# A change to a kernel

A Trainium2 kernel in raw Bass for eight cores. Each change is traced through the code before it is run; then its result is given, and at the end why.

## The inputs

From the reference program:

~~~python
D_MODEL = 2048
BATCH = 8
SEQ = 4096
DEPTH = 1
DEC_BATCH = 16
DEC_SEQ = 2048
MIX_WIDTH = D_MODEL
HEAD_DIM = 128
ATTN_WIDTH = MIX_WIDTH // 2
N_HEADS = ATTN_WIDTH // HEAD_DIM
N_KV = 2
GROUP = N_HEADS // N_KV
KV_WIDTH = N_KV * HEAD_DIM
WINDOW = 128
BLOCK = 128
ROPE_THETA = 10000.0
GMLP_WIDTH = MIX_WIDTH - ATTN_WIDTH
GMLP_HEAD_DIM = 128
N_GMLP_HEADS = GMLP_WIDTH // GMLP_HEAD_DIM
CHUNK = 128
PLE_DIM = 256
EPS = 1e-6
IN_SPLITS = (
    ATTN_WIDTH,
    ATTN_WIDTH + KV_WIDTH,
    ATTN_WIDTH + 2 * KV_WIDTH,
    2 * ATTN_WIDTH + 2 * KV_WIDTH,
    2 * ATTN_WIDTH + 2 * KV_WIDTH + GMLP_WIDTH,
    2 * ATTN_WIDTH + 2 * KV_WIDTH + 2 * GMLP_WIDTH,
)
IN_WIDTH = 2 * ATTN_WIDTH + 2 * KV_WIDTH + 3 * GMLP_WIDTH
def setup_inputs(seed: int = 0) -> dict:
    key = jax.random.key(seed)
    ks = jax.random.split(key, 16)
    f = jnp.float32
    nrm = jax.random.normal
    return {
        "x_prompt": nrm(ks[0], (BATCH, SEQ, D_MODEL), f),
        "x_sample": nrm(ks[1], (DEC_BATCH, DEC_SEQ, D_MODEL), f),
        "p_prompt": nrm(ks[2], (DEPTH, BATCH, SEQ, PLE_DIM), f),
        "p_sample": nrm(ks[3], (DEPTH, DEC_BATCH, DEC_SEQ, PLE_DIM), f),
        "pre_norm_g": 1.0 + 0.05 * nrm(ks[4], (DEPTH, D_MODEL), f),
        "w_in": nrm(ks[5], (DEPTH, D_MODEL, IN_WIDTH), f) * D_MODEL ** -0.5,
        "attn_sink": 0.5 * nrm(ks[6], (DEPTH, N_HEADS), f),
        "gmlp_ln_g": 1.0 + 0.05 * nrm(ks[7], (DEPTH, GMLP_WIDTH), f),
        "gmlp_ln_b": 0.02 * nrm(ks[8], (DEPTH, GMLP_WIDTH), f),
        "gmlp_ws": nrm(ks[9], (DEPTH, N_GMLP_HEADS, CHUNK, CHUNK), f) * CHUNK ** -0.5,
        "gmlp_bs": 1.0 + 0.05 * nrm(ks[10], (DEPTH, N_GMLP_HEADS, CHUNK), f),
        "w_out": nrm(ks[11], (DEPTH, MIX_WIDTH, D_MODEL), f) * MIX_WIDTH ** -0.5,
        "post_norm_g": 1.0 + 0.05 * nrm(ks[12], (DEPTH, D_MODEL), f),
        "w_pe": nrm(ks[13], (DEPTH, PLE_DIM, D_MODEL), f) * PLE_DIM ** -0.5,
        "w_pg": nrm(ks[14], (DEPTH, D_MODEL, D_MODEL), f) * D_MODEL ** -0.5,
    }
~~~

## The kernel

This version passes the check below. Parts that the changes do not touch are left out, as marked.

~~~python
import math
from contextlib import ExitStack
import numpy as np
import concourse.bass as bass
import concourse.mybir as mybir
from concourse.bass_utils import run_bass_kernel_spmd
F32 = mybir.dt.float32
BF16 = mybir.dt.bfloat16
AF = mybir.ActivationFunctionType
ALU = mybir.AluOpType
AX = mybir.AxisListType
D = 2048
INW = 5632
NB = 4
# ... lines 15 to 21 stand in the diff
        self.passed = {}
    def wait_ge(self, sem, value):
        if value > self.passed.get(sem.name, 0):
            self.passed[sem.name] = value
            self.eng.wait_ge(sem, value)
def build(seqs, rows_a, rows_b):
    nc = bass.Bass("TRN2", target_bir_lowering=False)
    def din(name, shape):
        return nc.dram_tensor(name, shape, F32, kind="ExternalInput").ap()
    xin = {"a": din("xa", [rows_a, D]), "b": din("xb", [rows_b, D])}
    pin = {"a": din("pa", [rows_a, 256]), "b": din("pb", [rows_b, 256])}
    yout = {"a": nc.dram_tensor("ya", [rows_a, D], F32, kind="ExternalOutput").ap(),
            "b": nc.dram_tensor("yb", [rows_b, D], F32, kind="ExternalOutput").ap()}
# ... lines 35 to 38 left out
    pre_g = din("pre_g", [1, D])
# ... lines 40 to 46 left out
    win_s = nc.dram_tensor("win_s", [11, 128, 8192], BF16).ap()
    wout_s = nc.dram_tensor("wout_s", [4, 128, 8192], BF16).ap()
    wpg_s = nc.dram_tensor("wpg_s", [4, 128, 8192], BF16).ap()
    wpe_s = nc.dram_tensor("wpe_s", [4, 128, 1024], BF16).ap()
    with ExitStack() as st:
        st.enter_context(nc.allow_non_contiguous_dma(reason="tiny per-partition parameter loads"))
        def sb(name, shape, dt):
            return st.enter_context(nc.sbuf_tensor("sb_" + name, shape, dt))
        def sem(name):
            return st.enter_context(nc.semaphore(name))
        RBt = sb("RB", [128, 12288], BF16)
        hT = RBt[:, :].rearrange("p (k t) -> p k t", k=16)
        hb = sb("hb", [128, 2, 2048], BF16)
# ... lines 60 to 66 stand in the diff
        amT = XHt[:, :].bitcast(BF16).rearrange("p (k t) -> p k t", k=16)
        ys = sb("ys", [128, 4, 2048], F32)
        QTt = sb("QT", [128, 4096], BF16)
        qT = QTt[:, :].rearrange("p (h t) -> p h t", h=8)
# ... lines 71 to 78 stand in the diff
        x1T = GUt[:, :].rearrange("p (k t) -> p k t", k=16)
        NNt = sb("NN", [128, 4096], BF16)
# ... lines 81 to 87 stand in the diff
        ropeA = sb("ropeA", [128, 512], F32)
        ropeB = sb("ropeB", [128, 512], F32)
# ... lines 90 to 95 stand in the diff
        ident = sb("ident", [128, 128], BF16)
        ones = sb("ones", [128, 128], BF16)
        maskP = sb("maskP", [128, 128], BF16)
        maskN = sb("maskN", [128, 128], BF16)
        mf = sb("mf", [128, 128], F32)
# ... lines 101 to 115 stand in the diff
        C_SSQX, C_RX = 0, 6
        C_GSUM, C_GSSQ, C_GMEAN, C_GMSQ, C_GR = 12, 20, 24, 28, 32
        C_YSSQ, C_YT, C_YR = 36, 52, 56
        def col(c):
            return stt[:, c:c + 1]
        w_in_v = w_in.rearrange("(kc p) n -> p kc n", p=128)
        w_out_v = w_out.rearrange("(kc p) n -> p kc n", p=128)
        w_pg_v = w_pg.rearrange("(kc p) n -> p kc n", p=128)
        w_pe_v = w_pe.rearrange("(kc p) n -> p kc n", p=128)
        bank_full = [sem("bank_full%d" % i) for i in range(8)]
        bank_taken = [sem("bank_taken%d" % i) for i in range(8)]
        setup_in = sem("setup_in")
# ... lines 128 to 138 stand in the diff
        xr_in = [sem("xr_in%d" % i) for i in range(4)]
        cs_in = sem("cs_in")
# ... lines 141 to 145 left out
        x_rms = sem("x_rms")
        hb_done = sem("hb_done")
# ... lines 148 to 160 left out
        x1b_done = sem("x1b_done")
# ... lines 162 to 170 left out
        NT = len(tiles)
        KV0, ROPE0, MASK0 = [0], [0], [0]
# ... lines 173 to 181 left out
        def rope_slot(t, r):
            T = tiles[t]
            return r if r < T["nkv"] else T["hl"] + (r - T["nkv"]) % NB
        def rope_before(t, r):
            half = rope_slot(t, r) % 2
            n = ROPE0[t] + r - 1
            while n >= 0:
                u = max(i for i in range(NT) if ROPE0[i] <= n)
                if rope_slot(u, n - ROPE0[u]) % 2 == half:
# ... lines 191 to 193 left out
        def h_block(n):
            u = max(i for i in range(NT) if KV0[i] <= n)
            return u, n - KV0[u]
        def h_slots(t):
            done = {g: [] for g in range(17)}
            begun = {g: [] for g in range(17)}
            if t + 1 < NT:
                left, pend = list(range(tiles[t + 1]["nkv"])), []
                for g in range(0, 16, 2):
                    if len(pend) >= 2:
                        done[g].append(pend.pop(0))
                    if left:
                        begun[g].append(left.pop(0))
                        pend.append(begun[g][-1])
                done[16] = pend
                assert not left
            return done, begun
# ... lines 211 to 245 stand in the diff
            bank, use = PS[key]
            g.wait_ge(bank_full[bank], use + 1)
            return bank
# ... lines 249 to 251 left out
        PIECES = ["kv", "q0", "q1", "vg0", "vg1", "ga0", "ga1", "u0", "u1", "gg0", "gg1",
                  "w0", "w1", "w2", "w3", "pg0", "pg1", "pg2", "pg3"]
        NP = len(PIECES)
        def last_key(n):
            t, pi = divmod(n, NP)
            name = PIECES[pi]
            if name == "kv":
                return ("kv", t, tiles[t]["nkv"] - 1)
            if name[0] == "q":
                return ("q", t, int(name[1]), 3)
            if name[:2] == "vg":
                return ("vg", t, int(name[2]), 3)
            if name[0] == "w":
                return ("w", t, int(name[1]), 3)
            if name[:2] == "pg":
                return ("pga", t, int(name[2]), 3)
            return (name[:-1], t, 4 * int(name[-1]) + 3)
        @block.tensor
        def _(eng):
            g = Gate(eng)
            def take(key):
# ... lines 273 to 275 left out
                g.wait_ge(bank_taken[bank], use)
# ... lines 277 to 288 stand in the diff
                    ins = eng.transpose(out=psb[out_bank][:, c * 128:(c + 1) * 128], in_=src(c), identity=ident[:, :])
                ins.then_inc(bank_full[out_bank], 1)
            def h_transposes(t, s):
                i = (KV0[t] + s) % 2
                for half in range(2):
                    k = take(("h", t, s, half))
                    g.wait_ge(hb_done, KV0[t] + s + 1)
                    transposes(None, lambda c: hb[:, i, (half * 8 + c) * 128:(half * 8 + c + 1) * 128], 8, k)
# ... lines 297 to 301 left out
            def mm_tok(t, key, ws, slot):
# ... lines 303 to 305 left out
                for kc in range(16):
                    ins = eng.matmul(psum[k][:, :], lhsT=hT[:, kc, slot * 128:(slot + 1) * 128],
                                     rhs=wr[:, ws, kc * 512:(kc + 1) * 512], start=(kc == 0), stop=(kc == 15))
                ins.then_inc(bank_full[k], 1)
            def mm_feat(t, key, ws, cg):
                k = take(key)
                c0 = tiles[t]["hl"] * 128
                for kc in range(16):
                    ins = eng.matmul(psum[k][:, :], lhsT=wr[:, ws, kc * 512 + cg * 128:kc * 512 + (cg + 1) * 128],
                                     rhs=hT[:, kc, c0:c0 + 512], start=(kc == 0), stop=(kc == 15))
                ins.then_inc(bank_full[k], 1)
            def att_qk(t, ui):
                T = tiles[t]
                n, gr = ui % NB, ui // NB
# ... lines 320 to 329 left out
            def att_pv(t, ui):
                T = tiles[t]
                gr = ui // NB
                own, js = near(T, ui)
                k_o = take(("o", t, ui))
                g.wait_ge(masked, masks_up_to(t, ui))
# ... lines 336 to 359 left out
            for t, T in enumerate(tiles):
# ... lines 361 to 401 left out
                for i in range(4):
                    ws = weights(t, 11 + i)
                    for b in range(NB):
# ... lines 405 to 407 left out
                        for fc in range(16):
                            ins = eng.matmul(psum[k][:, :], lhsT=amT[:, fc, b * 128:(b + 1) * 128],
                                             rhs=wr[:, ws, fc * 512:(fc + 1) * 512], start=(fc == 0), stop=(fc == 15))
# ... lines 411 to 418 left out
                for b in range(NB):
# ... lines 420 to 426 stand in the diff
                    m = 4 * t + i
                    for b in range(NB):
                        k_a, k_b = take(("pga", t, i, b)), take(("pgb", t, i, b))
                        taken(g, ("x", t, b, 0))
                        taken(g, ("x", t, b, 1))
                        for kc in range(16):
                            ins = eng.matmul(psum[k_a][:, :], lhsT=x1T[:, kc, b * 128:(b + 1) * 128],
                                             rhs=wr[:, ws, kc * 512:(kc + 1) * 512], start=(kc == 0), stop=(kc == 15))
                        ins.then_inc(bank_full[k_a], 1)
                        g.wait_ge(wpe_in[m % 2], 16 * (m // 2 + 1))
                        taken(g, ("p", t))
                        for c in range(2):
                            ins = eng.matmul(psum[k_b][:, :], lhsT=pT[:, c, b * 128:(b + 1) * 128],
                                             rhs=wpe[:, m % 2, c * 512:(c + 1) * 512], start=(c == 0), stop=(c == 1))
# ... lines 441 to 446 left out
        def _(eng):
# ... lines 448 to 472 stand in the diff
                g.wait_ge(xh_in[i], 16 * (n // 2 + 1))
                if n >= 2:
                    filled(g, ("h", *h_block(n - 2), 1))
                if t > 0:
                    g.wait_ge(x1_done, 4 * t)
                eng.activation(out=hb[:, i, :], in_=xh[:, i, :], func=AF.Square,
# ... lines 479 to 486 stand in the diff
                if t > 0:
                    g.wait_ge(x1_done, 4 * t)
                out_of(key, eng.copy(out=hT[:, 0:8, s * 128:(s + 1) * 128],
                                     in_=psb[k][:, :].rearrange("p (c t) -> p c t", c=8)))
            def rope_out(t, r):
                T = tiles[t]
                key = ("rt", t, r)
                k = filled(g, key)
                if r < T["nkv"]:
                    nh, dst = 2, kT[:, :, r * 128:(r + 1) * 128]
                else:
                    gr, b = divmod(r - T["nkv"], 4)
                    nh, dst = 4, qT[:, 4 * gr:4 * gr + 4, b * 128:(b + 1) * 128]
                out_of(key, eng.copy(out=dst, in_=psb[k][:, 0:nh * 128].rearrange("p (h t) -> p h t", h=nh)))
            def exps(t, ui):
                T = tiles[t]
                own, js = near(T, ui)
# ... lines 504 to 510 stand in the diff
                    out_of(key, eng.activation(out=PT[:, ui % 2, jj, :], in_=psum[k][:, :], func=AF.Exp, scale=SCALE))
            g.wait_ge(setup_in, 16 * N_SETUP)
            eng.activation(out=esink[:, :], in_=esink[:, :], func=AF.Exp).then_inc(act_setup, 1)
            k = filled(g, "wsT")
            out_of("wsT", eng.copy(out=wsT[:, :, :].rearrange("p h q -> p (h q)"), in_=psb[k][:, :]))
# ... lines 516 to 539 stand in the diff
                        out_of(key, eng.activation(out=gv[:, b, half * 512:(half + 1) * 512], in_=psum[k][:, :],
                                                   func=AF.Gelu, accum_out=col(C_GSUM + 2 * b + half)))
                        if half == 0 and b == 0:
                            rope_out(t, nkv + 7)
                        if half == 1:
                            taken(g, ("vg", t, 0, b))
                            taken(g, ("vg", t, 1, b))
                            eng.activation(out=junk[:, :], in_=gv[:, b, :], func=AF.Square,
                                           accum_out=col(C_GSSQ + b)).then_inc(gv_ssq, 1)
# ... lines 549 to 551 left out
                hooks = {"ga0": [0, 1], "ga1": [2, 3], "u0": [4, 5], "u1": [6, 7], "gg0": [], "gg1": []}
# ... lines 553 to 560 stand in the diff
                        h = 4 * int(name[-1]) + cg
                        key = (name[:-1], t, h)
                        k = filled(g, key)
                        if name[:-1] == "ga":
                            out_of(key, eng.activation(out=gaT[:, h, :], in_=psum[k][:, :], func=AF.Silu))
                        elif name[:-1] == "u":
                            out_of(key, eng.activation(out=uT[:, h, :], in_=psum[k][:, :], func=AF.Gelu))
                        else:
                            n = 8 * t + h
                            if n >= 2:
                                g.wait_ge(gg_done, n - 1)
# ... lines 572 to 581 stand in the diff
                        if t > 0:
                            g.wait_ge(out_done[b], 16 * t)
                        k = filled(g, key)
                        eng.copy(out=ys[:, b, i * 512:(i + 1) * 512], in_=psum[k][:, :])
# ... lines 586 to 588 left out
                        out_of(key, eng.activation(out=junk[:, js * 512:(js + 1) * 512], in_=psum[k][:, :],
                                                   func=AF.Square, accum_out=col(C_YSSQ + 4 * b + i)))
                key = ("p", t)
                k = filled(g, key)
                filled(g, ("qk", t, 7, len(near(T, 7)[1]) - 1))
                out_of(key, eng.copy(out=pT.rearrange("p c t -> p (c t)"), in_=psb[k][:, :]))
# ... lines 595 to 597 left out
                def cast(b):
# ... lines 599 to 607 stand in the diff
                    if b + 1 < NB:
                        cast(b + 1)
                    for half in range(2):
                        key = ("x", t, b, half)
                        k = filled(g, key)
                        out_of(key, eng.copy(out=x1T[:, half * 8:half * 8 + 8, b * 128:(b + 1) * 128],
                                             in_=psb[k][:, :].rearrange("p (c t) -> p c t", c=8)))
                done, begun = h_slots(t)
                filled(g, ("sp", t, 3, 1))
                for i in range(4):
                    for b in range(NB):
                        n = 4 * i + b
                        key = ("pga", t, i, b)
                        k = filled(g, key)
                        if n >= 2:
                            taken(g, ("pgb", t, (n - 2) // 4, (n - 2) % 4))
# ... lines 624 to 631 left out
        def _(eng):
# ... lines 633 to 636 left out
            def step(ins):
                ins.then_inc(dve_step, 1)
# ... lines 639 to 663 stand in the diff
                eng.tensor_scalar(out=col(C_RX + s), in0=col(C_SSQX + s), scalar1=1.0 / D, scalar2=EPS,
# ... lines 665 to 670 stand in the diff
                out_of(key, eng.tensor_copy(out=hT[:, 8:16, s * 128:(s + 1) * 128],
                                            in_=psb[k][:, :].rearrange("p (c t) -> p c t", c=8)))
            def rope(t, r, key, nh, release):
                slot = rope_slot(t, r)
                w = nh * 128
                k = filled(g, key)
# ... lines 677 to 683 left out
                eng.tensor_tensor(out=av, in0=psv, in1=cosb.unsqueeze(1).unsqueeze(1).to_broadcast([128, nh, 2, 64]),
                                  op=ALU.mult)
                eng.tensor_tensor(out=bv[:, :, 0, :], in0=psv[:, :, 1, :],
                                  in1=sinb.unsqueeze(1).to_broadcast([128, nh, 64]), op=ALU.mult)
                ins = eng.tensor_tensor(out=bv[:, :, 1, :], in0=psv[:, :, 0, :],
                                        in1=sinb.unsqueeze(1).to_broadcast([128, nh, 64]), op=ALU.mult)
# ... lines 690 to 692 left out
            def att_out(t, ui):
                gr, n = ui // NB, ui % NB
                rs = ui % 2
# ... lines 696 to 703 left out
                key = ("o", t, ui)
                k_o = filled(g, key)
                after_step()
                out_of(key, eng.tensor_tensor(out=tmpA[:, rs, :], in0=psum[k_o][:, :], in1=Rr[:, rs, :], op=ALU.mult))
                taken(g, key)
                for h in range(4):
                    taken(g, ("ga", t, 4 * gr + h))
                eng.tensor_tensor(out=amT[:, 4 * gr:4 * gr + 4, n * 128:(n + 1) * 128],
                                  in0=tmpA[:, rs, :].rearrange("p (h q) -> p h q", h=4),
                                  in1=gaT[:, 4 * gr:4 * gr + 4, n * 128:(n + 1) * 128], op=ALU.mult).then_inc(am_att, 1)
            g.wait_ge(setup_in, 16 * N_SETUP)
            eng.tensor_copy(out=wsb, in_=wsf).then_inc(dve_setup, 1)
            for half in range(2):
                key = ("wsum", half)
                k = filled(g, key)
                for h4 in range(4):
                    h = 4 * half + h4
                    ins = eng.scalar_tensor_tensor(out=Bias[:, h, :], in0=psum[k][:, h4 * 128:(h4 + 1) * 128],
                                                   scalar=lnb[:, h:h + 1], in1=bs_bc[:, h * 128:(h + 1) * 128],
                                                   op0=ALU.mult, op1=ALU.add)
                out_of(key, ins)
            g.wait_ge(act_setup, 1)
# ... lines 726 to 750 stand in the diff
                gr_ = stt[:, C_GR:C_GR + 4]
# ... lines 752 to 755 left out
                step(eng.tensor_scalar(out=mean, in0=mean, scalar1=1.0 / 1024, scalar2=None, op0=ALU.mult))
                after_step()
                step(eng.tensor_tensor(out=msq, in0=mean, in1=mean, op=ALU.mult))
                after_step()
                step(eng.scalar_tensor_tensor(out=gr_, in0=gssq, scalar=1.0 / 1024, in1=msq, op0=ALU.mult, op1=ALU.subtract))
# ... lines 761 to 765 left out
                for b in range(NB):
                    eng.tensor_scalar(out=nn[:, b, :], in0=gv[:, b, :], scalar1=stt[:, C_GMEAN + b:C_GMEAN + b + 1],
                                      scalar2=stt[:, C_GR + b:C_GR + b + 1],
                                      op0=ALU.subtract, op1=ALU.mult).then_inc(nn_done, 1)
                hooks = {"ga0": [], "ga1": [0, 1], "u0": [2, 3], "u1": [4, 5], "gg0": [6, 7], "gg1": []}
# ... lines 771 to 778 stand in the diff
                        if name[:-1] == "gg":
# ... lines 780 to 782 left out
                            eng.tensor_tensor(out=uT[:, h, :], in0=uT[:, h, :], in1=sg[:, cg % 2, :],
                                              op=ALU.mult).then_inc(gg_done, 1)
                for b in range(NB):
                    for hq in range(2):
                        key = ("sp", t, b, hq)
                        rs = hq
                        k = filled(g, key)
                        for h in range(4):
                            hh = 4 * hq + h
                            ins = eng.scalar_tensor_tensor(out=tmpA[:, rs, h * 128:(h + 1) * 128],
                                                           in0=psum[k][:, h * 128:(h + 1) * 128], scalar=lng[:, hh:hh + 1],
                                                           in1=Bias[:, hh, :], op0=ALU.mult, op1=ALU.add)
# ... lines 795 to 797 left out
                        eng.tensor_tensor(out=amT[:, 8 + 4 * hq:8 + 4 * hq + 4, b * 128:(b + 1) * 128],
                                          in0=tmpA[:, rs, :].rearrange("p (h q) -> p h q", h=4),
                                          in1=uT[:, 4 * hq:4 * hq + 4, b * 128:(b + 1) * 128],
                                          op=ALU.mult).then_inc(am_sp, 1)
# ... lines 802 to 806 left out
                eng.tensor_scalar(out=yr, in0=yt, scalar1=1.0 / D, scalar2=EPS, op0=ALU.mult, op1=ALU.add).then_inc(y_var, 1)
# ... lines 808 to 810 left out
                for b in range(NB):
# ... lines 812 to 815 left out
                    eng.tensor_tensor(out=ys[:, b, :], in0=ys[:, b, :], in1=xrl[b], op=ALU.add).then_inc(x1_done, 1)
                done, begun = h_slots(t)
                for i in range(4):
                    for b in range(NB):
# ... lines 820 to 826 left out
                        g.wait_ge(x1b_done, 4 * t + 4)
# ... lines 828 to 836 left out
        def _(eng):
# ... lines 838 to 843 left out
            for (dst, sign, cmp) in ((ident, -1, ALU.is_equal), (maskP, -1, ALU.is_ge), (maskN, 1, ALU.is_ge)):
# ... lines 845 to 847 left out
                setup(eng.tensor_copy(out=dst[:, :], in_=mf[:, :]))
            setup(eng.memset(ones[:, :], 1.0))
            def rope_add(t, r, key, nh):
# ... lines 851 to 856 left out
                if before is not None:
                    filled(g, ("rt", *before))
                else:
                    filled(g, "wsT")
                taken(g, key)
# ... lines 862 to 874 stand in the diff
                            m = maskP if s < own else maskN
                            taken(g, ("qk", t, ui, jj))
# ... lines 877 to 884 stand in the diff
            def load_cs(t):
                T = tiles[t]
# ... lines 887 to 891 left out
            def load_xh(t, s):
                T = tiles[t]
                n = KV0[t] + s
                if t > 0:
                    filled(g, ("w", t - 1, 3, 3))
                if n >= 2:
                    g.wait_ge(hb_done, n - 1)
                eng.dma_start(out=xh[:, n % 2, :], in_=xin[T["which"]][rows(T, s - T["hl"]), :]).then_inc(xh_in[n % 2], 16)
            def load_piece(n):
# ... lines 901 to 954 stand in the diff
            load(wsf, ws_d.rearrange("h p q -> p h q"))
# ... lines 956 to 968 stand in the diff
                        filled(g, ("h", t, T["nkv"] - 1, 1))
# ... lines 970 to 983 stand in the diff
                            for s in begun[4 * i + b]:
# ... lines 985 to 987 left out
                            if i == 3:
                                g.wait_ge(y_out, 16 * t + 12 + b + 1)
                                eng.dma_start(out=yout[T["which"]][rows(T, b), :], in_=ys[:, b, :]).then_inc(out_done[b], 16)
# ... lines 991 to 997 stand in the diff
    return np.concatenate([np.cos(ang), np.sin(ang)], axis=1).astype(np.float32)
_NC_CACHE = {}
def _weights_map(pre_norm_g, w_in, attn_sink, gmlp_ln_g, gmlp_ln_b, gmlp_ws, gmlp_bs, w_out, post_norm_g, w_pe, w_pg):
    c = np.ascontiguousarray
    return {
        "w_in": c(w_in[0]), "w_out": c(w_out[0]), "w_pg": c(w_pg[0]), "w_pe": c(w_pe[0]),
        "pre_g": c(pre_norm_g[0:1]), "post_g": c(post_norm_g[0:1]), "sink": c(attn_sink[0:1]),
# ... lines 1005 to 1031 left out
~~~

## The check

Each version is built for the chip and then run in the instruction-level simulator with its race detector on. The run must end, and the outputs must be finite and agree with the reference within bounds. A version can fail by a data race, a semaphore race, a deadlock, NaN or inf, wrong values, a read of memory that it has not written, or a refusal by the build. The simulator fills memory that was never written with NaN and refuses most reads of bytes that still belong to an earlier tile. The race detector takes semaphore waits and drains, with what follows from them, as order. Queue order serves between TensorE's matmuls and transposes, except in the row-tile case below; on another engine it does not order a compute instruction's write after an earlier compute instruction's read, whatever the distance. It also counts as data races, when nothing orders them, two engines on one PSUM bank and 32-partition quadrant, reads included; two matmuls from different row tiles of one tiling mode into one bank and quadrant; and two Pool instructions in which different Q7 cores both read or both write the same 16 partitions, the cores being counted from each operand's start partition. A wait on an engine's compute instruction covers its earlier compute instructions. Most reads of SBUF or PSUM bytes last written under another tensor's name are refused, padding included.

## Change 1, to the kernel above

~~~diff
--- before.py
+++ after.py
@@ -15,7 +15,6 @@
 EPS = 1e-6
 SCALE = 128.0 ** -0.5
 WIN_ORDER = [2, 0, 1, 7, 8, 3, 4, 5, 6, 9, 10]
-N_SCRATCH = 36
 class Gate:
     def __init__(self, eng):
         self.eng = eng
@@ -60,7 +59,6 @@
         rbf = RBt[:, :].bitcast(F32)
         xrl = [rbf[:, 0:2048], rbf[:, 2048:4096], rbf[:, 4096:6144],
                hb[:, :, :].rearrange("p s c -> p (s c)").bitcast(F32)]
-        x1b = sb("x1b", [128, 2, 2048], BF16)
         XHt = sb("XH", [128, 4096], F32)
         xh = XHt[:, :].rearrange("p (s c) -> p s c", s=2)
         gv = XHt[:, :].rearrange("p (b c) -> p b c", b=4)
@@ -71,8 +69,9 @@
         pf = QTt[:, 0:2048].bitcast(F32).rearrange("p (b c) -> p b c", b=4)
         pbb = QTt[:, 2048:3072].rearrange("p (b c) -> p b c", b=4)
         pT = QTt[:, 3072:4096].rearrange("p (c t) -> p c t", c=2)
-        kT = sb("kT", [128, 2, 768], BF16)
-        vv = sb("vv", [128, 6, 256], BF16)
+        KVt = sb("KV", [128, 3072], BF16)
+        kT = KVt[:, 0:1536].rearrange("p (g t) -> p g t", g=2)
+        vv = KVt[:, 1536:3072].rearrange("p (s c) -> p s c", s=6)
         GUt = sb("GU", [128, 8192], BF16)
         gaT = GUt[:, 0:4096].rearrange("p (h t) -> p h t", h=8)
         uT = GUt[:, 4096:8192].rearrange("p (h t) -> p h t", h=8)
@@ -81,7 +80,9 @@
         nn = NNt[:, :].rearrange("p (b c) -> p b c", b=4)
         sig = NNt[:, 0:2048].bitcast(F32).rearrange("p (s c) -> p s c", s=2)
         tmp2 = NNt[:, 2048:4096].bitcast(F32).rearrange("p (s c) -> p s c", s=2)
-        PT = sb("PT", [128, 2, 3, 512], BF16)
+        PTt = sb("PT", [128, 3072], BF16)
+        PT = PTt[:, :].rearrange("p (u j c) -> p u j c", u=2, j=3)
+        x1b = [PTt[:, 0:2048], KVt[:, 0:2048]]
         Rr = sb("Rr", [128, 2, 512], F32)
         tmpA = sb("tmpA", [128, 2, 512], F32)
         sg = sb("sg", [128, 2, 512], F32)
@@ -90,6 +91,7 @@
         qr = sb("qr", [128, 2, 512], BF16)
         junk = sb("junk", [128, 1024], BF16)
         postg = sb("postg", [128, 2048], F32)
+        preg = sb("preg", [128, 2048], F32)
         cs = sb("cs", [128, 6, 128], F32)
         Bias = sb("Bias", [128, 8, 128], F32)
         wsT = sb("wsT", [128, 8, 128], BF16)
@@ -101,15 +103,11 @@
         esink = sb("esink", [128, 8], F32)
         lng = sb("lng", [128, 8], F32)
         lnb = sb("lnb", [128, 8], F32)
-        gk = sb("gk", [128, 16], F32)
         stt = sb("stt", [128, 64], F32)
         wr = sb("wr", [128, 2, 8192], BF16)
         wpe = sb("wpe", [128, 2, 1024], BF16)
         psum = [st.enter_context(nc.psum_tensor("ps%d" % i, [128, 512], F32)) for i in range(8)]
         psb = [p[:, :].bitcast(BF16) for p in psum]
-        stF = [ys[:, 0, :], ys[:, 1, :], ys[:, 2, :]]
-        ybf = ys[:, 3, :].bitcast(BF16)
-        stB = [ybf[:, 0:2048], ybf[:, 2048:4096]]
         bs_bc = tmpA[:, :, :].rearrange("p s c -> p (s c)")
         wsf = sg[:, :, :].rearrange("p s (h q) -> p (s h) q", h=4)
         wsb = qr[:, :, :].rearrange("p s (h q) -> p (s h) q", h=4)
@@ -128,11 +126,10 @@
         pool_setup = sem("pool_setup")
         act_setup = sem("act_setup")
         dve_setup = sem("dve_setup")
-        conv_in = [sem("conv_in%d" % i) for i in range(3)]
-        conv_act = sem("conv_act")
-        conv_dve = sem("conv_dve")
-        win_kept = [sem("win_kept%d" % i) for i in range(2)]
-        scratch_kept = [sem("scratch_kept%d" % i) for i in range(2)]
+        wr_kept = [sem("wr_kept%d" % i) for i in range(2)]
+        wpe_kept = [sem("wpe_kept%d" % i) for i in range(2)]
+        wr_cast = [sem("wr_cast%d" % i) for i in range(2)]
+        wpe_cast = [sem("wpe_cast%d" % i) for i in range(2)]
         wr_in = [sem("wr_in%d" % i) for i in range(2)]
         wpe_in = [sem("wpe_in%d" % i) for i in range(2)]
         xh_in = [sem("xh_in%d" % i) for i in range(2)]
@@ -211,35 +208,14 @@
         def rows(T, s):
             r0 = T["row0"] + (T["b0"] + s) * 128
             return slice(r0, r0 + 128)
-        jobs = []
-        scratch_srcs = []
-        for (wv, kept) in ((w_out_v, wout_s), (w_pg_v, wpg_s)):
-            for i in range(4):
-                for q in range(4):
-                    scratch_srcs.append((wv[:, 4 * q:4 * q + 4, i * 512:(i + 1) * 512],
-                                         kept[i, :, q * 2048:(q + 1) * 2048], 4))
-        for i in range(4):
-            scratch_srcs.append((w_pe_v[:, :, i * 512:(i + 1) * 512], wpe_s[i, :, :], 2))
-        jobs_of = {}
-        def plan_jobs():
-            n_scratch = 0
-            for pi in range(-1, 11):
-                first = len(jobs)
-                if pi + 1 < 11:
-                    jobs.extend(("win", pi + 1, q) for q in range(4))
-                if pi >= 0:
-                    for _ in range(4):
-                        if n_scratch < N_SCRATCH:
-                            jobs.append(("scratch", n_scratch, 0))
-                            n_scratch += 1
-                jobs_of[pi] = range(first, len(jobs))
-        plan_jobs()
-        def act_jobs_to(j):
-            return (j + 1) // 2
-        def dve_jobs_to(j):
-            return j // 2 + 1
-        def last_job_of_win(pi):
-            return jobs.index(("win", pi, 3))
+        def piece_in(n):
+            if n < NP:
+                return wr_cast[n % 2], 16 * (n // 2 + 1)
+            return wr_in[n % 2], 16 * (n // 2 + 1 - (10 if n % 2 == 0 else 9))
+        def wpe_loaded(m):
+            if m < 4:
+                return wpe_cast[m % 2], 16 * (m // 2 + 1)
+            return wpe_in[m % 2], 16 * (m // 2 - 1)
         PS = {}
         block = st.enter_context(nc.Block())
         def filled(g, key):
@@ -277,12 +253,7 @@
                 return bank
             def weights(t, pi):
                 n = t * NP + pi
-                if n < 11:
-                    j = last_job_of_win(n)
-                    g.wait_ge(conv_act, act_jobs_to(j))
-                    g.wait_ge(conv_dve, dve_jobs_to(j))
-                else:
-                    g.wait_ge(wr_in[n % 2], 16 * (n // 2 + 1) - 16 * (6 if n % 2 == 0 else 5))
+                g.wait_ge(*piece_in(n))
                 return n % 2
             def transposes(key, src, n, out_bank):
                 for c in range(n):
@@ -420,7 +391,7 @@
                     for half in range(2):
                         k = take(("x", t, b, half))
                         g.wait_ge(x1b_done, 4 * t + b + 1)
-                        transposes(None, lambda c: x1b[:, b % 2, (half * 8 + c) * 128:(half * 8 + c + 1) * 128], 8, k)
+                        transposes(None, lambda c: x1b[b % 2][:, (half * 8 + c) * 128:(half * 8 + c + 1) * 128], 8, k)
                 done, begun = h_slots(t)
                 for i in range(4):
                     ws = weights(t, 15 + i)
@@ -448,25 +419,6 @@
             g = Gate(eng)
             def out_of(key, ins):
                 ins.then_inc(bank_taken[PS[key][0]], 1)
-            def convert(pi):
-                for j in jobs_of[pi]:
-                    if j % 2 == 1:
-                        kind, n, q = jobs[j]
-                        g.wait_ge(conv_in[j % 3], 16 * (j // 3 + 1))
-                        if kind == "win":
-                            if n >= 2:
-                                filled(g, last_key(n - 2))
-                                g.wait_ge(win_kept[n % 2], 16 * (n // 2))
-                            for kc in range(4):
-                                ins = eng.mul(out=wr[:, n % 2, q * 2048 + kc * 512:q * 2048 + (kc + 1) * 512],
-                                              in_=stF[j % 3][:, kc * 512:(kc + 1) * 512],
-                                              mul=gk[:, 4 * q + kc:4 * q + kc + 1])
-                        else:
-                            w = scratch_srcs[n][2] * 512
-                            if n >= 2:
-                                g.wait_ge(scratch_kept[n % 2], 16 * (n // 2))
-                            ins = eng.copy(out=stB[n % 2][:, 0:w], in_=stF[j % 3][:, 0:w])
-                        ins.then_inc(conv_act, 1)
             def h_begin(t, s):
                 n = KV0[t] + s
                 i = n % 2
@@ -479,8 +431,6 @@
                                accum_out=col(C_SSQX + s)).then_inc(x_ssq, 1)
                 g.wait_ge(x_var, n + 1)
                 eng.sqrt(out=col(C_RX + s), in_=col(C_RX + s)).then_inc(x_sd, 1)
-                g.wait_ge(x_rms, n + 1)
-                eng.mul(out=hb[:, i, :], in_=xh[:, i, :], mul=col(C_RX + s)).then_inc(hb_done, 1)
             def h_out(t, s):
                 key = ("h", t, s, 0)
                 k = filled(g, key)
@@ -504,7 +454,7 @@
                 if ui >= 2:
                     filled(g, ("d", t, ui - 2))
                 elif t > 0:
-                    filled(g, ("d", t - 1, ui + 6))
+                    filled(g, ("x", t - 1, 2, 1))
                 for jj in range(len(js)):
                     key = ("qk", t, ui, jj)
                     k = filled(g, key)
@@ -516,24 +466,18 @@
             for s in range(tiles[0]["nkv"]):
                 h_begin(0, s)
                 h_out(0, s)
-            convert(-1)
             for t, T in enumerate(tiles):
                 nkv = T["nkv"]
-                if t == 0:
-                    convert(0)
                 if t > 0:
-                    filled(g, ("d", t - 1, 7))
+                    filled(g, ("x", t - 1, 3, 1))
                     filled(g, ("pgb", t - 1, 3, 3))
                 for s in range(1, nkv):
                     rope_out(t, s - 1)
                 for gr in range(2):
-                    if t == 0:
-                        convert(1 + gr)
                     for b in range(NB):
                         rope_out(t, nkv + 4 * gr + b - 1)
+                g.wait_ge(hb_done, KV0[t + 1])
                 for half in range(2):
-                    if t == 0:
-                        convert(3 + half)
                     for b in range(NB):
                         key = ("vg", t, half, b)
                         k = filled(g, key)
@@ -553,8 +497,6 @@
                 for pi in range(5, 11):
                     name = PIECES[pi]
                     qk = hooks[name]
-                    if t == 0:
-                        convert(pi)
                     for cg in range(4):
                         if cg == 2 and qk:
                             exps(t, qk[0])
@@ -572,10 +514,6 @@
                             out_of(key, eng.activation(out=sg[:, cg % 2, :], in_=psum[k][:, :], func=AF.Silu))
                     if qk:
                         exps(t, qk[1])
-                if t == 0:
-                    g.wait_ge(conv_dve, len(jobs) // 2)
-                    g.wait_ge(scratch_kept[0], 16 * N_SCRATCH // 2)
-                    g.wait_ge(scratch_kept[1], 16 * N_SCRATCH // 2)
                 for i in range(4):
                     for b in range(NB):
                         key = ("w", t, i, b)
@@ -599,9 +537,9 @@
                     g.wait_ge(x1_done, 4 * t + b + 1)
                     if b >= 2:
                         filled(g, ("x", t, b - 2, 1))
-                    elif t > 0:
-                        filled(g, ("x", t - 1, b + 2, 1))
-                    eng.copy(out=x1b[:, b % 2, :], in_=ys[:, b, :]).then_inc(x1b_done, 1)
+                    else:
+                        filled(g, ("d", t, 7))
+                    eng.copy(out=x1b[b % 2], in_=ys[:, b, :]).then_inc(x1b_done, 1)
                 g.wait_ge(am_sp, 8 * t + 8)
                 cast(0)
                 for b in range(NB):
@@ -639,25 +577,6 @@
                 steps[0] += 1
             def after_step():
                 g.wait_ge(dve_step, steps[0])
-            def convert(pi):
-                for j in jobs_of[pi]:
-                    if j % 2 == 0:
-                        kind, n, q = jobs[j]
-                        g.wait_ge(conv_in[j % 3], 16 * (j // 3 + 1))
-                        if kind == "win":
-                            if n >= 2:
-                                filled(g, last_key(n - 2))
-                                g.wait_ge(win_kept[n % 2], 16 * (n // 2))
-                            for kc in range(4):
-                                ins = eng.tensor_scalar(out=wr[:, n % 2, q * 2048 + kc * 512:q * 2048 + (kc + 1) * 512],
-                                                        in0=stF[j % 3][:, kc * 512:(kc + 1) * 512],
-                                                        scalar1=gk[:, 4 * q + kc:4 * q + kc + 1], scalar2=None, op0=ALU.mult)
-                        else:
-                            w = scratch_srcs[n][2] * 512
-                            if n >= 2:
-                                g.wait_ge(scratch_kept[n % 2], 16 * (n // 2))
-                            ins = eng.tensor_copy(out=stB[n % 2][:, 0:w], in_=stF[j % 3][:, 0:w])
-                        ins.then_inc(conv_dve, 1)
             def h_begin(t, s):
                 n = KV0[t] + s
                 g.wait_ge(x_ssq, n + 1)
@@ -665,6 +584,9 @@
                                   op0=ALU.mult, op1=ALU.add).then_inc(x_var, 1)
                 g.wait_ge(x_sd, n + 1)
                 eng.reciprocal(out=col(C_RX + s), in_=col(C_RX + s)).then_inc(x_rms, 1)
+                g.wait_ge(x_rms, n + 1)
+                eng.scalar_tensor_tensor(out=hb[:, n % 2, :], in0=xh[:, n % 2, :], scalar=col(C_RX + s), in1=preg[:, :],
+                                         op0=ALU.mult, op1=ALU.mult).then_inc(hb_done, 1)
             def h_out(t, s):
                 key = ("h", t, s, 1)
                 k = filled(g, key)
@@ -726,25 +648,17 @@
             for s in range(tiles[0]["nkv"]):
                 h_begin(0, s)
                 h_out(0, s)
-            convert(-1)
             for t, T in enumerate(tiles):
                 nkv = T["nkv"]
-                if t == 0:
-                    convert(0)
                 if t > 0:
-                    filled(g, ("d", t - 1, 7))
+                    filled(g, ("x", t - 1, 3, 1))
                 for s in range(nkv):
                     key = ("kv", t, s)
                     k = rope(t, s, key, 2, False)
                     out_of(key, eng.tensor_copy(out=vv[:, s, :], in_=psum[k][:, 256:512]))
                 for gr in range(2):
-                    if t == 0:
-                        convert(1 + gr)
                     for b in range(NB):
                         rope(t, nkv + 4 * gr + b, ("q", t, gr, b), 4, True)
-                if t == 0:
-                    convert(3)
-                    convert(4)
                 gs = stt[:, C_GSUM:C_GSUM + 8].rearrange("p (b t) -> p b t", t=2)
                 mean = stt[:, C_GMEAN:C_GMEAN + 4]
                 msq = stt[:, C_GMSQ:C_GMSQ + 4]
@@ -771,8 +685,6 @@
                 for pi in range(5, 11):
                     name = PIECES[pi]
                     pv = hooks[name]
-                    if t == 0:
-                        convert(pi)
                     for cg in range(4):
                         if cg in (1, 3) and len(pv) > cg // 2:
                             att_out(t, pv[cg // 2])
@@ -862,13 +774,40 @@
                 eng.tensor_tensor(out=qv[:, :, 0, :], in0=av[:, :, 0, :], in1=bv[:, :, 0, :], op=ALU.subtract)
                 eng.tensor_tensor(out=qv[:, :, 1, :], in0=av[:, :, 1, :], in1=bv[:, :, 1, :],
                                   op=ALU.add).then_inc(qr_done, 1)
+            def cast_in(n):
+                if n >= 2:
+                    filled(g, last_key(n - 2))
+                    g.wait_ge(wr_kept[n % 2], 16 * (n // 2))
+                if n < 11:
+                    src = w_in_v[:, :, WIN_ORDER[n] * 512:(WIN_ORDER[n] + 1) * 512]
+                elif n < 15:
+                    src = w_out_v[:, :, (n - 11) * 512:(n - 10) * 512]
+                else:
+                    src = w_pg_v[:, :, (n - 15) * 512:(n - 14) * 512]
+                eng.dma_start(out=wr[:, n % 2, :].rearrange("p (k c) -> p k c", k=16), in_=src).then_inc(wr_cast[n % 2], 16)
+            def cast_in_pe(m):
+                if m >= 2:
+                    filled(g, ("pgb", 0, m - 2, 3))
+                    g.wait_ge(wpe_kept[m % 2], 16 * (m // 2))
+                eng.dma_start(out=wpe[:, m % 2, :].rearrange("p (k c) -> p k c", k=2),
+                              in_=w_pe_v[:, :, m * 512:(m + 1) * 512]).then_inc(wpe_cast[m % 2], 16)
+            cast_in(0)
             for t, T in enumerate(tiles):
+                if t == 0:
+                    cast_in(1)
                 for s in range(T["nkv"]):
                     rope_add(t, s, ("kv", t, s), 2)
                 for gr in range(2):
+                    if t == 0:
+                        cast_in(2 + gr)
                     for b in range(NB):
                         rope_add(t, T["nkv"] + 4 * gr + b, ("q", t, gr, b), 4)
+                if t == 0:
+                    for n in range(4, 7):
+                        cast_in(n)
                 for ui in range(8):
+                    if t == 0 and ui in (2, 4, 6):
+                        cast_in(6 + ui // 2)
                     own, js = near(T, ui)
                     for jj, s in enumerate(js):
                         if s != own:
@@ -877,8 +816,20 @@
                             pv = PT[:, ui % 2, jj, :].rearrange("p (h q) -> p h q", h=4)
                             eng.tensor_tensor(out=pv, in0=pv, in1=m[:, :].unsqueeze(1).to_broadcast([128, 4, 128]),
                                               op=ALU.mult).then_inc(masked, 1)
+                if t == 0:
+                    for n in range(10, 16):
+                        cast_in(n)
+                    cast_in_pe(0)
+                    cast_in_pe(1)
                 g.wait_ge(pf_in, 16 * (t + 1))
                 eng.tensor_copy(out=pbb, in_=pf).then_inc(p_cast, 1)
+                if t == 0:
+                    cast_in(16)
+                    for i in range(1, 4):
+                        if 16 + i < NP:
+                            cast_in(16 + i)
+                        if i + 1 < 4:
+                            cast_in_pe(i + 1)
         @block.sync
         def _(eng):
             g = Gate(eng)
@@ -901,54 +852,34 @@
                 t, pi = divmod(n, NP)
                 if pi < 11:
                     src = win_s[WIN_ORDER[pi], :, :]
-                    g.wait_ge(win_kept[0], 16 * 6)
-                    g.wait_ge(win_kept[1], 16 * 5)
                 else:
                     src = wout_s[pi - 11, :, :] if pi < 15 else wpg_s[pi - 15, :, :]
-                    g.wait_ge(scratch_kept[0], 16 * N_SCRATCH // 2)
-                    g.wait_ge(scratch_kept[1], 16 * N_SCRATCH // 2)
                 filled(g, last_key(n - 2))
-                if n < 13:
-                    g.wait_ge(win_kept[n % 2], 16 * (6 if n % 2 == 0 else 5))
+                g.wait_ge(wr_kept[0], 16 * 10)
+                g.wait_ge(wr_kept[1], 16 * 9)
                 eng.dma_start(out=wr[:, n % 2, :], in_=src).then_inc(wr_in[n % 2], 16)
+            def keep_piece(n):
+                if n < 11:
+                    dst = win_s[WIN_ORDER[n], :, :]
+                else:
+                    dst = wout_s[n - 11, :, :] if n < 15 else wpg_s[n - 15, :, :]
+                g.wait_ge(wr_cast[n % 2], 16 * (n // 2 + 1))
+                eng.dma_start(out=dst, in_=wr[:, n % 2, :]).then_inc(wr_kept[n % 2], 16)
+            def keep_wpe(m):
+                g.wait_ge(wpe_cast[m % 2], 16 * (m // 2 + 1))
+                eng.dma_start(out=wpe_s[m, :, :], in_=wpe[:, m % 2, :]).then_inc(wpe_kept[m % 2], 16)
             def load_wpe(t, i):
                 m = 4 * t + i
                 if m >= 2:
                     filled(g, ("pgb", (m - 2) // 4, (m - 2) % 4, 3))
-                g.wait_ge(scratch_kept[0], 16 * N_SCRATCH // 2)
-                g.wait_ge(scratch_kept[1], 16 * N_SCRATCH // 2)
+                g.wait_ge(wpe_kept[0], 32)
+                g.wait_ge(wpe_kept[1], 32)
                 eng.dma_start(out=wpe[:, m % 2, :], in_=wpe_s[i, :, :]).then_inc(wpe_in[m % 2], 16)
-            def convert(pi):
-                for j in jobs_of[pi]:
-                    kind, n, q = jobs[j]
-                    if j >= 3:
-                        if (j - 3) % 2 == 1:
-                            g.wait_ge(conv_act, act_jobs_to(j - 3))
-                        else:
-                            g.wait_ge(conv_dve, dve_jobs_to(j - 3))
-                    if kind == "win":
-                        p = WIN_ORDER[n]
-                        eng.dma_start(out=stF[j % 3].rearrange("p (k c) -> p k c", k=4),
-                                      in_=w_in_v[:, 4 * q:4 * q + 4, p * 512:(p + 1) * 512]).then_inc(conv_in[j % 3], 16)
-                        if q == 3:
-                            g.wait_ge(conv_act, act_jobs_to(j))
-                            g.wait_ge(conv_dve, dve_jobs_to(j))
-                            eng.dma_start(out=win_s[p, :, :], in_=wr[:, n % 2, :]).then_inc(win_kept[n % 2], 16)
-                    else:
-                        src, dst, nk = scratch_srcs[n]
-                        eng.dma_start(out=stF[j % 3][:, 0:nk * 512].rearrange("p (k c) -> p k c", k=nk),
-                                      in_=src).then_inc(conv_in[j % 3], 16)
-                        if j % 2 == 1:
-                            g.wait_ge(conv_act, act_jobs_to(j))
-                        else:
-                            g.wait_ge(conv_dve, dve_jobs_to(j))
-                        eng.dma_start(out=dst, in_=stB[n % 2][:, 0:nk * 512]).then_inc(scratch_kept[n % 2], 16)
             load = lambda out, in_: eng.dma_start(out=out, in_=in_).then_inc(setup_in, 16)
             load(postg[:, :], post_g.partition_broadcast(128))
             load(esink[:, :], sink.partition_broadcast(128))
             load(bs_bc, bs_d.partition_broadcast(128))
-            for kc in range(16):
-                load(gk[:, kc:kc + 1], pre_g[0:1, kc * 128:(kc + 1) * 128].rearrange("o p -> p o"))
+            load(preg[:, :], pre_g.partition_broadcast(128))
             for h in range(8):
                 load(lng[:, h:h + 1], ln_g[0:1, h * 128:(h + 1) * 128].rearrange("o p -> p o"))
                 load(lnb[:, h:h + 1], ln_b[0:1, h * 128:(h + 1) * 128].rearrange("o p -> p o"))
@@ -956,13 +887,14 @@
             load_cs(0)
             for s in range(tiles[0]["nkv"]):
                 load_xh(0, s)
-            convert(-1)
             for t, T in enumerate(tiles):
                 for pi, name in enumerate(PIECES):
                     n = t * NP + pi
-                    if n < 11:
-                        convert(pi)
-                    if n + 1 >= 11 and n + 1 < NT * NP:
+                    if t == 0:
+                        keep_piece(n)
+                        if pi >= 15:
+                            keep_wpe(pi - 15)
+                    if n + 1 >= NP and n + 1 < NT * NP:
                         load_piece(n + 1)
                     if name == "w0":
                         filled(g, ("gg", t, 7))
@@ -970,14 +902,15 @@
                         for b in range(NB):
                             eng.dma_start(out=xrl[b], in_=xin[T["which"]][rows(T, b), :]).then_inc(xr_in[b], 16)
                     if name == "w3":
-                        load_wpe(t, 0)
+                        if t > 0:
+                            load_wpe(t, 0)
                         filled(g, ("qk", t, 7, len(near(T, 7)[1]) - 1))
                         r0 = T["row0"] + T["b0"] * 128
                         eng.dma_start(out=pf, in_=pin[T["which"]][r0:r0 + NB * 128, :].rearrange("(b p) c -> p b c", p=128)
                                       ).then_inc(pf_in, 16)
                     if name[:2] == "pg":
                         i = int(name[2])
-                        if i + 1 < 4:
+                        if i + 1 < 4 and t > 0:
                             load_wpe(t, i + 1)
                         done, begun = h_slots(t)
                         for b in range(NB):
@@ -991,7 +924,7 @@
             for b in range(NB):
                 g.wait_ge(out_done[b], 16 * NT)
     return nc
-N_SETUP = 36
+N_SETUP = 21
 def _cs_table():
     inv = 1.0 / (10000.0 ** (np.arange(0, 128, 2, dtype=np.float32) / np.float32(128)))
     ang = np.arange(4096, dtype=np.float32)[:, None] * inv[None, :].astype(np.float32)
~~~

### Trace

1. Hunks in order.
- Constants and buffers: `N_SCRATCH`, `gk`, `stF`, `stB` and the own `x1b` go. `x1b` becomes `[PTt[:, 0:2048], KVt[:, 0:2048]]`; kT and vv become views of `KVt`; `preg` is added.
- Semaphores: the conv and scratch ones are replaced by `wr_kept`, `wpe_kept`, `wr_cast`, `wpe_cast`.
- Planning: the job plan goes; `piece_in(n)` and `wpe_loaded(m)` are defined.
- TensorE: `weights` waits on `piece_in(n)`; the x transposes read `x1b[b % 2]`.
- ScalarE: `convert` goes, the hb multiply goes, guards move from "d" to "x" keys, a wait on `hb_done` precedes gv.
- VectorE: `convert` goes, the hb product with `preg` is added, the guard moves.
- Pool: `cast_in` and `cast_in_pe` are added.
- SP: `keep_piece` and `keep_wpe` are added, `load_piece` starts at piece 19, `load_wpe` runs only for t > 0. `N_SETUP` becomes 21.

2. Setup count. The SP loads are postg, esink, bs_bc and preg (4), then 8 lng and 8 lnb (20), then wsf (21). This equals `N_SETUP = 21`. VectorE waits for all of them before its first `h_begin`, so `preg` is written before it is read.

3. Does the new hb product run in order? ScalarE writes hb[i] with Square and increments `x_ssq`; VectorE waits `x_ssq >= n + 1`, so its write to hb follows, and the ScalarE waits on `xh_in` and `("h", n-2, 1)` carry over. The reciprocal increments `x_rms`, and the product waits `x_rms >= n + 1`. The Trainium skill's Vector engine page says the drain alone does not make such a scalar read safe, and this wait supplies the order. All operands are SBUF tiles starting at partition 0.
For the next write of that slot of `stt`, `load_xh` waits `hb_done`, and its DMA leads through `xh_in` and `x_ssq` back to VectorE. gv overlays xh, and ScalarE now waits `hb_done >= KV0[t + 1]` first. The lines that append to KV0 are left out.

4. Do the x1b aliases collide with PT, kT or vv? `cast(0)` and `cast(1)` wait for `("d", t, 7)`. The d key already released PT for rewriting, and TensorE completes in order, so the attention reads of PT, kT and vv are done. `cast(2)` and `cast(3)` wait for x of b-2.
In the next tile kT (ScalarE) and vv (VectorE) wait for `("x", t-1, 3, 1)`, the last read of x1b[1]. `exps` with ui 0 or 1 waits for `("x", t-1, 2, 1)`, the last read of x1b[0]. Reader and writer share one tensor name. This is closed.

5. The weight pieces in `piece_in`. For n = 0 it gives `wr_cast[0] >= 16`; n = 18 gives `wr_cast[0] >= 160`, the tenth even piece. For n = 19 it gives `wr_in[1] >= 16*(9+1-9)` = 16, and n = 20 gives `wr_in[0] >= 16*(11-10)` = 16. `load_piece` first handles n = 19, so the first increments match. The kept totals are 10 even and 9 odd pieces, matching the constants 160 and 144 in `load_piece`.

6. Can Pool stall the attention part of tile 0?
- `cast_in(2)` waits for the last kv and `wr_kept[0] >= 16`. SP's `keep_piece(0)` gives that, and piece 1 is already cast.
- `cast_in(4..6)` wait for q1, vg0 and vg1, after all rope_adds have been issued.
- At ui = 2, `cast_in(7)` waits for `("ga", 0, 3)`; piece 5 is in, and the VectorE hooks place att_out 0 and 1 only in ga1.
- At ui = 4, piece 8 waits for ga1; masks 0 and 1 are done. At ui = 6, piece 9 waits for u0, whose PV units 2 and 3 are masked.
- Pieces 10 to 15 wait on keys through `("w", 0, 2, 3)` and on keeps that SP makes in order.
The exact TensorE interleaving is left out, but the printed hooks agree with it.

7. The middle of tile 0. SP at w3 runs `keep_piece(14)`, skips `load_wpe` because t = 0, and sends pf. Pool has issued `cast_in_pe(0)` and `cast_in_pe(1)`, incrementing `wpe_cast[0]` and `wpe_cast[1]` to 16. It then receives pf, writes pbb, and issues `cast_in(16)`, which needs `wr_kept[0] >= 128`, that is the even pieces 0 to 14. This is met.

8. Who tells TensorE that wpe is in? The pg loop in the printed kernel reads `g.wait_ge(wpe_in[m % 2], 16 * (m // 2 + 1))`. The TensorE hunks of the diff touch `weights` and the x transposes, and the latter ends with `ws = weights(t, 15 + i)`. The line with `wpe_in` lies below it, outside every hunk, and so stands unchanged. The new helper `wpe_loaded(m)` is defined, but none of the printed lines calls it.
For t = 0, i = 0: m = 0, and the wait is `wpe_in[0] >= 16`.

9. Who increments `wpe_in`? Only `load_wpe` does. Its calls are `if t > 0: load_wpe(t, 0)` and `if i + 1 < 4 and t > 0: load_wpe(t, i + 1)`. In tile 0 there is therefore no increment; `cast_in_pe` raises `wpe_cast` instead. The first increment would be `load_wpe(1, 0)`, in SP's tile 1 at w3.

10. Can SP reach that call while TensorE waits? TensorE stops in pg0, b = 0, after the k_a matmuls: `("pga", 0, 0, 0)` is filled, while `("pgb", 0, 0, 0)` is not. SP must first get through tile 0.
At n = 18 it runs `keep_piece(18)`, which needs piece 18 cast. Pool's `cast_in(17)` waits for `("pga", 0, 0, 3)`, which TensorE never reaches, so piece 17 is never cast and SP stops at `keep_piece(17)` at the latest. Independently, SP's output stores in pg3 need `y_out`, which needs these results. So SP waits on Pool, Pool waits on TensorE, and TensorE waits on an SP DMA of tile 1.

11. Does the Gate filter remove the wait? It issues when `value > self.passed.get(sem.name, 0)`; 16 > 0 with nothing passed before, so it is issued. No setup line prints an increment of `wpe_in` either.

12. Remaining places. `cast_in` is an fp32 to bf16 DMA issued on Pool; the Trainium skill's DMA page ties casts to that engine, so this is legal. `keep_piece` reads wr while TensorE reads it, and the next `cast_in` waits for both. ys no longer serves as a staging buffer, so the ScalarE waits removed before the w copies have nothing left to guard.

13. Weighing. No earlier race, unwritten read or build refusal appears in the printed lines. The unchanged `wpe_in` wait in tile 0 has no possible increment before it, on any schedule, and it closes a cycle through Pool and SP. The forecast is a hang in the first pg piece of the first tile.

Verdict before the run: it deadlocks (chance of passing: 3 in 100).

### Result

The version deadlocked.

~~~text
DeadlockException: Deadlock detected!
simulate(): machine quiescent with 5 timeline(s) still parked — deadlock:
  Core 0: PE waits for SP, SP waits for DVE, DVE waits for PE.
  Core 0: PE is stuck at I-1537 (EventSemaphore, just before kernel.py:410): wpe_in0 (Sem130) is 0 and must be >= 16. SP I-43073 (DMACopy, kernel.py:877) would add 16, but comes 64 instructions after I-43009, where SP is stuck; 29 more instructions would add to it.
  Core 0: SP is stuck at I-43009 (EventSemaphore, just before kernel.py:850): hb_done (Sem148) is 5 and must be >= 6. DVE I-35110 (TensorScalarPtr, kernel.py:588) would add 1, but comes 11 instructions after I-35099, where DVE is stuck; 84 more instructions would add to it.
  Core 0: DVE is stuck at I-35099 (EventSemaphore, just before kernel.py:736): bank_full7 (Sem107) is 17 and must be >= 18. PE I-1539 (Matmult, kernel.py:410) would add 1, but comes 2 instructions after I-1537, where PE is stuck; 331 more instructions would add to it.
  Core 0: PL is stuck at I-41605 (EventSemaphore, just before kernel.py:787): bank_full4 (Sem104) is 18 and must be >= 19. PE I-1597 (Matmult, kernel.py:404) would add 1, but comes 60 instructions after I-1537, where PE is stuck; 331 more instructions would add to it.
  Core 0: ACT is stuck at I-29516 (EventSemaphore, just before kernel.py:433): x_var (Sem145) is 5 and must be >= 6. DVE I-35106 (TensorScalarPtr, kernel.py:583) would add 1, but comes 7 instructions after I-35099, where DVE is stuck; 84 more instructions would add to it.
~~~

## Trying a fix

Steps 8 to 10 of the trace found this fault: PE is stuck at `wpe_in0`, which is 0 and must be at least 16; SP I-43073, its first increment, belongs to `load_wpe(1, 0)`. The wait must use `wpe_loaded(m)`. SP itself is parked earlier, at `hb_done` 5 of 6.

~~~diff
--- before.py
+++ after.py
@@ -405,5 +405,5 @@
                                              rhs=wr[:, ws, kc * 512:(kc + 1) * 512], start=(kc == 0), stop=(kc == 15))
                         ins.then_inc(bank_full[k_a], 1)
-                        g.wait_ge(wpe_in[m % 2], 16 * (m // 2 + 1))
+                        g.wait_ge(*wpe_loaded(m))
                         taken(g, ("p", t))
                         for c in range(2):
~~~

For m = 0 to 3 TensorE now waits for `wpe_cast` at 16, 16, 32, 32, which Pool supplies. For m = 4 and 5 it waits for `wpe_in` at 16, the first increment that SP makes. Pool's casts of pieces 17 and 18 need only earlier matmuls and keeps, so the cycle opens. The remaining risk is a race in the new overlays, reached only after tile 0; the printed guards seem to cover those. Chance of passing: 88 in 100.

The patched version passed the check.

The run confirms the swapped wait and reaches the later tiles; it was not run on a chip. The patch cures the fault, gives up no part of the change, and no other place to mend shows. "The wait must use `wpe_loaded(m)`" is too strong: the same semaphores and counts written out would serve. "reached only after tile 0" is false: `cast(0)` to `cast(3)` write both `x1b` overlays in tile 0.

## Why change 1 failed

A wait for a load has to count an increment made by the load of those very bytes or by something ordered after it, and that increment must be able to come before the wait. Before the change `load_wpe` ran in tile 0 too, so `wpe_in` rose for m = 0 as well and `16 * (m // 2 + 1)` fitted every m. After it, tile 0's wpe comes from Pool and raises `wpe_cast`, while TensorE still waits for `wpe_in`, which SP first raises in tile 1, behind waits that need TensorE's results. A chip would hang too, since the code leaves a semaphore wait that nothing can meet; the Trainium skill's page on debugging hangs names unsatisfiable waits as a usual cause.

The trace in hindsight. The forecast before the first run was right. Step 8, the unchanged wait, and step 9, its incrementer gated by `t > 0`, decided it.

Step 10's bound, "SP stops at `keep_piece(17)` at the latest", holds, but SP stopped earlier, in the pg1 piece, at the wait in `load_xh` for the next tile's input. What is false in step 10 is "SP waits on Pool", and with it step 13's "closes a cycle through Pool and SP": SP waits for DVE, and DVE for PE. Pool is parked outside that cycle.

Step 3 left the appends to KV0 open, and step 6 rested on left-out TensorE interleaving. The first run reached the pg section of tile 0, which settles step 6's doubt, and the patched version passed, so neither hid a fault that the check finds.

To carry over. When a change moves some or all of a buffer's loads to another semaphore, list every wait on the old one and check that the increments it counts can still come before it and still stand for the load it needs, starting with the first tile; a new helper that nothing calls can be a sign of a wait left behind.
